# A change to a kernel

A Trainium2 kernel in raw Bass. Each change is traced through the code before it is run; then its result is given, and at the end why.

## The inputs

From the reference program:

~~~python
D_MODEL = 1024
BATCH = 1
SEQ = 512
DEPTH = 1
DN_ALPHA = (2.0 * DEPTH) ** 0.25
DN_BETA = (8.0 * DEPTH) ** -0.25
LN_EPS = 1e-5
NEG = -1e30
BIG = 1e6
POOL_WINDOWS = (2, 4, 8, 16)
POOL_GROUP = D_MODEL // 8
POOL_WIDTH = POOL_GROUP * len(POOL_WINDOWS)
NSA_HEAD_DIM = 64
NSA_HEADS = D_MODEL // 128
NSA_KV_HEADS = 2
NSA_HPG = NSA_HEADS // NSA_KV_HEADS
NSA_WIDTH = NSA_HEADS * NSA_HEAD_DIM
NSA_KV_WIDTH = 3 * 2 * NSA_KV_HEADS * NSA_HEAD_DIM
CMP_LEN = 32
CMP_STRIDE = 16
CMP_HIDDEN = 2 * NSA_HEAD_DIM
SLC_LEN = 64
SLC_TOPN = 8
WIN_LEN = 512
Q_BLOCK = 128
REL_BUCKETS = 32
REL_MAX_DIST = 128
SSD_D_INNER = D_MODEL
SSD_HEAD_DIM = 64
SSD_HEADS = SSD_D_INNER // SSD_HEAD_DIM
SSD_GROUPS = 4
SSD_HPG = SSD_HEADS // SSD_GROUPS
SSD_STATE = 128
SSD_CONV = 4
SSD_CHUNK = 128
SSD_XBC = SSD_D_INNER + 2 * SSD_GROUPS * SSD_STATE
SSD_IN_WIDTH = SSD_D_INNER + SSD_XBC + SSD_HEADS
N_EXPERTS = 16
N_EXPERT_GROUPS = 4
EXPERTS_PER_GROUP = N_EXPERTS // N_EXPERT_GROUPS
~~~

The reference program's inputs, by name, type and shape:

~~~text
x: float32 [1, 512, 1024]
ln0_g: float32 [1024]
ln0_b: float32 [1024]
w_in: float32 [1, 1024, 7976]
pool_w: float32 [1, 4, 128, 128]
pool_scale: float32 [1, 512]
cmp_k_pe: float32 [1, 32, 64]
cmp_k_w1: float32 [1, 2048, 128]
cmp_k_w2: float32 [1, 128, 64]
cmp_v_pe: float32 [1, 32, 64]
cmp_v_w1: float32 [1, 2048, 128]
cmp_v_w2: float32 [1, 128, 64]
rel_bias: float32 [32, 8]
conv_w: float32 [1, 4, 2048]
conv_b: float32 [1, 2048]
dt_bias: float32 [1, 16]
a_log: float32 [1, 16]
d_skip: float32 [1, 16]
ssd_norm_g: float32 [1, 1024]
w_br_pool: float32 [1, 512, 1024]
w_br_nsa: float32 [1, 512, 1024]
w_br_ssd: float32 [1, 1024, 1024]
w_out: float32 [1, 1024, 1024]
ln1_g: float32 [1, 1024]
ln1_b: float32 [1, 1024]
router_w: float32 [1024, 16]
router_b: float32 [16]
exp_w1: float32 [1, 16, 1024, 512]
exp_w3: float32 [1, 16, 1024, 512]
exp_w2: float32 [1, 16, 512, 1024]
ln2_g: float32 [1, 1024]
ln2_b: float32 [1, 1024]
~~~

## The kernel

This version passes the check below. Parts that the changes do not touch are left out, as marked.

~~~python
import math
from contextlib import ExitStack
import numpy as np
import concourse.bass as bass
from concourse import mybir
F32 = mybir.dt.float32
ALU = mybir.AluOpType
ACT = mybir.ActivationFunctionType
AX = mybir.AxisListType
P = 128
T = 512
D = 1024
TB = T // P
# ... lines 14 to 17 left out
HEADS, KVG, HPG, DH = 8, 2, 4, 64
BUCKETS = 32
MAX_DIST = 128
CMP_LEN, CMP_STRIDE = 32, 16
NCMP = (T - CMP_LEN) // CMP_STRIDE + 1
WINDOWS = (2, 4, 8, 16)
SG, SE, SP, SN = 4, 4, 64, 128
SH = SG * SE
NE, DE = 16, 512
FT = DE // P
SPARE = (2 * T - NE) // P
CM_PROJ = 28
# ... lines 30 to 33 left out
C_LN0G, C_LN0B, C_LN1G, C_LN1B, C_PS, C_CW, C_CB, C_NG, C_PEK, C_PEV, C_END = (
# ... lines 35 to 37 left out
R_DTB, R_ALOG, R_DSK, R_RB = 0, 16, 32, 48
def build_program(nc, x, w_cm, w_tm, w_vd, cols, rows, lnrows, fixed, onehot, table, pool_w, w1c_in, w2kv,
                  w_out, w_rt, e13, e2, out, bias_dram, xs_dram, ys_dram):
    with ExitStack() as ctx:
# ... lines 42 to 45 left out
        bank = [ctx.enter_context(nc.psum_tensor(f"bank{i}", [P, 512], F32)) for i in range(8)]
        r_mid = sb("r_mid", [P, 4096 + SLOTS * D + 4096])
        r_h, r_ring, r_qkv = (r_mid[:, a:b] for a, b in ((0, 4096), (4096, 9216), (9216, 13312)))
        r_big = sb("r_big", [P, 6 * 4096])
        r_tmp = sb("r_tmp", [P, 5632])
        r_late = sb("r_late", [P, 6144])
        r_o, r_oT, r_pool = (r_late[:, i * 2048:(i + 1) * 2048] for i in range(3))
        colv = sb("colv", [P, C_END])
        fix = sb("fix", [P, K_END])
        rowv = sb("rowv", [P, 4 * SH])
        small = sb("small", [P, 1280])
        vbd = sb("vbd", [P, KVG, HPG, DH])
        kcT = sb("kcT", [P, NCMP])
        def view(region, off, *dims):
            v = region[:, off:off + int(np.prod(dims))]
            names = "abcde"[:len(dims)]
            if len(dims) == 1:
                return v
            return v.rearrange(f"p ({' '.join(names)}) -> p {' '.join(names)}",
                               **{n: d for n, d in zip(names[1:], dims[1:])})
        hT = view(r_h, 0, KT, T)
        ring = view(r_ring, 0, SLOTS, KT, P)
        h1T = view(r_ring, 0, KT, T)
        zs = view(r_big, 0, TB, D)
        ytok = view(r_big, 4096, TB, D)
        xsT = view(r_big, 8192, 8, T)
        yT = view(r_big, 12288, 8, T)
        bcT = view(r_big, 16384, 8, T)
        strips = view(r_big, 20480, HEADS, T)
        btok = view(r_big, 20480, TB, SG, SN)
        xin = view(r_big, 0, TB, D)
        xnorm = view(r_big, 4096, TB, D)
        wz = [view(r_big, 12288, KT, 512), view(r_big, 4096, KT, 512)]
        wvd = view(r_big, 8192, KT, VD)
        w1c = view(r_big, 16384, 2, 16, P)
        wo = view(r_big, 16384, 2, KT, 512)
        qT = view(r_qkv, 0, 4, T)
        kT = [view(r_qkv, 2048, T), view(r_qkv, 2560, T)]
        vtok = view(r_qkv, 3072, TB, 2, KVG, DH)
        mT = view(r_qkv, 0, KT, T)
        tok2 = view(r_o, 0, 2, KVG, T)
        oacc = view(r_o, 0, TB, HEADS, DH)
        oT = view(r_oT, 0, 4, T)
# ... lines 89 to 94 stand in the diff
        eoff = fix[:, K_EOFF:K_EOFF + NE]
        thr = fix[:, K_THR:K_THR + 3]
        spare_i = fix[:, K_SPI:K_SPI + SPARE]
        lower16 = fix[:, K_LOW16:K_LOW16 + NE * NE].rearrange("p (i j) -> p i j", i=NE)
        lower = fix[:, K_LOW:K_LOW + 16].rearrange("p (i j) -> p i j", i=4)
        invc = fix[:, K_INV:K_INV + 64].rearrange("p (g w) -> p g w", g=4)
        used = [0]
        def sm(*dims):
            n = int(np.prod(dims))
            used[0] += n
            assert used[0] <= 1280
            return view(small, used[0] - n, *dims)
        stats, mv, sdev, rstd = sm(TB, 2, 6), sm(TB, 2), sm(TB), sm(TB)
        dtx, dtm, dte, dt, dta = sm(TB, SH), sm(TB, SH), sm(TB, SH), sm(TB, SH), sm(TB, SH)
        acs, negacs, eacs, decin, cdec = sm(TB, SH), sm(TB, SH), sm(TB, SH), sm(TB, SH), sm(TB, SH)
        expa = sm(SH)
        ngate = sm(TB, 3, HEADS)
        nmax, psums = sm(2, TB, HEADS), sm(2, TB, HEADS)
# ... lines 113 to 119 stand in the diff
        onehot_sb, table_sb = r_tmp[0:BUCKETS + 1, 0:REVN], r_tmp[0:BUCKETS + 1, REVN:REVN + HEADS]
        bias_sb = r_tmp[0:HEADS, 700:700 + REVN]
        w2c = view(r_tmp, 1400, 2, DH)
        hidc = view(r_tmp, 1600, 2, KVG, NCMP)
        poolw = view(r_tmp, 1800, 4, P)
        praw = view(r_tmp, 2320, T + 16)
        pw = [view(r_tmp, 2320 + 528 * (i + 1), T + 16) for i in range(2)]
        pr = view(r_tmp, 3904, T)
# ... lines 128 to 130 left out
        osc = view(r_tmp, 4608, HEADS, DH)
        xdt = [view(r_tmp, 0, D), view(r_o, 0, D)]
        xdd = view(r_tmp, 1024, D)
        xsd = view(r_tmp, 2048, D)
# ... lines 135 to 140 left out
        n1 = view(r_tmp, 0, TB, D)
        wrt = view(r_pool, 0, KT, NE)
        lnr = view(r_late, 0, 2, D)
        ew13 = [view(r, o, 2, KT, DE) for r, o in ((r_big, 0), (r_big, 12288), (r_mid, 0))]
        ew2 = [view(r, o + 8192, FT, D) for r, o in ((r_big, 0), (r_big, 12288), (r_mid, 0))]
        xg = [view(r_late, i * D, D) for i in range(3)]
        xgT = view(r_late, 3 * D, KT, P)
        eout = view(r_late, 4 * D, D)
# ... lines 149 to 155 stand in the diff
        gt, ge = view(r_pool, 704, TB * 4, 4, 4), view(r_pool, 960, TB * 4, 4, 4)
        big16 = view(r_pool, 704, NE, NE)
        rank, gsc, grank, ing = (view(r_pool, 1216, TB * 4, 4), view(r_pool, 1280, TB, 4),
                                 view(r_pool, 1296, TB, 4), view(r_pool, 1312, TB, 4))
        lmax, lsum, wden = view(r_pool, 1328, TB), view(r_pool, 1332, TB), view(r_pool, 1336, TB)
        slot_a, slot_b = view(r_pool, 1340, TB), view(r_pool, 1344, TB)
        cnt, spn, spx = view(r_pool, 1348, NE), view(r_pool, 1364, NE), view(r_pool, 1380, NE)
        slotf, spf = view(r_pool, 1396, TB, 2), view(r_pool, 1404, SPARE + 1)
        thr_gt = view(r_pool, 1412, NE, 3)
# ... lines 165 to 171 stand in the diff
            acs_mm acs_neg acs_exp bt_turned bt_copied xt_turned xt_copied xdt_done xdd_done xsd_done
            seg_mm seg_cap seg_exp seg_done y_mm y_read st_mm st_new y_gated y_sq y_ms y_sd y_norm y_turned yT_done
            gate_mm gate_sig br_mm br_used m_add mT_done mix_mm mix_read rt_mm rt_max rt_exp comb_done
            zero_tile zeroed_x zeroed_y sel_done pos_mm slots_done ld_ln1 tok_dve tok_gp st_h x_turned xT_act xT_dve
            up_mm up_silu hid_done h_turned hidT_done dn_mm out_act out_dve st_y back_a ln2_out""".split()
        S = {n: sem(n) for n in names}
        ld_x = [sem(f"ld_x{i}") for i in range(TB)]
        ld_z = [sem(f"ld_z{i}") for i in range(2)]
        ld_ring = [sem(f"ld_ring{i}") for i in range(SLOTS)]
        ld_w13 = [sem(f"ld_w13_{i}") for i in range(3)]
# ... lines 182 to 188 stand in the diff
            if i < 12:
                return S["act_freed"], i - 1
            return S["conv_sum"], 3 * (i - 11)
        units = [(br, qb, h) for br in range(2) for qb in range(TB) for h in range(HEADS)]
        nvalid = [7 + 8 * qb for qb in range(TB)]
# ... lines 194 to 196 left out
        def _(sp):
# ... lines 198 to 200 left out
            sp.dma_start(colv[:, :], cols).then_inc(S["ld_const"], 16)
            sp.dma_start(rowv[:, :], rows.partition_broadcast(P)).then_inc(S["ld_const"], 16)
            def load_tile(i):
                if i >= SLOTS:
                    sp.wait_ge(S["proj_done"], i - SLOTS + 1)
# ... lines 206 to 209 left out
            sp.dma_start(w1c, w1c_in).then_inc(S["ld_cmp"], 16)
            sp.dma_start(w2c, w2kv).then_inc(S["ld_cmp"], 16)
            sp.dma_start(onehot_sb, onehot).then_inc(S["ld_bias"], 16)
            sp.dma_start(table_sb, table).then_inc(S["ld_bias"], 16)
            for i in range(4, 8):
                load_tile(i)
# ... lines 216 to 226 stand in the diff
            skewed = bass.AP(bias_dram.tensor, 0, [[P * (REVN + 1), HEADS], [REVN + 1, P], [1, REVN]])
# ... lines 228 to 238 stand in the diff
                sp.wait_ge(S["proj_done"], CM_PROJ)
                sp.dma_start(ring[:, s, :, :], w_cm[CM_PROJ + s].rearrange("p (k n) -> p k n", k=KT)
                             ).then_inc(ld_ring[s], 16)
            sp.wait_ge(S["y_mm"], 16)
            for half in range(2):
                sp.dma_start(wo[:, half], w_out[half]).then_inc(S["ld_wo"], 16)
            with sp.Fori(1, KT) as j:
                for s in range(BR_TILES):
# ... lines 247 to 250 left out
                    src = w_cm[bass.ds(CM_PROJ + s + j * BR_TILES, 1), :, :].rearrange("a p (k n) -> (a p) k n", k=KT)
# ... lines 252 to 258 left out
            def load_tokens(tile, buf):
                sp.dma_start(xg[buf], xs_dram[bass.ds(tile * P, P), :]).then_inc(ld_xg[buf], 16)
# ... lines 261 to 284 left out
            n_spare = sp.value_load(spare_info[0:1, SPARE:SPARE + 1], min_val=0, max_val=SPARE)
            with sp.Fori(0, SPARE) as i:
# ... lines 287 to 299 left out
        def _(pe):
            mm = nc.tensor.matmul
            tr = nc.tensor.transpose
            pe.wait_ge(S["ld_const"], 16 * NCONST)
# ... lines 304 to 308 left out
            def proj(i):
                pe.wait_ge(ld_ring[i % SLOTS], 16 * (i // SLOTS + 1))
                if i >= 2:
                    pe.wait_ge(*release(i - 2))
                for k in range(KT):
                    last = mm(bank[i % 2][:, :], ring[:, i % SLOTS, k, :], hT[:, k, :], start=(k == 0), stop=(k == KT - 1))
                last.then_inc(S["proj_done"], 1)
            pe.wait_ge(S["hT_act"], KT // 2)
            pe.wait_ge(S["hT_dve"], KT // 2)
# ... lines 318 to 332 stand in the diff
            for i in range(2):
                mm(bank[6 + i][0:HEADS, 0:REVN // 2], table_sb, onehot_sb[:, i * REVN // 2:(i + 1) * REVN // 2],
                   start=True, stop=True).then_inc(S["bias_mm"], 1)
            pe.wait_ge(S["cmp_hid"], 2)
            for g in range(KVG):
                mm(bank[4][g * DH:(g + 1) * DH, 0:NCMP], w2c[:, 0, :], hidc[:, 0, g, :], start=True, stop=True)
            for g in range(KVG):
                for h in range(HPG):
                    last = mm(bank[5][32 * h:32 * h + NCMP, g * DH:(g + 1) * DH], hidc[:, 1, g, :], w2c[:, 1, :],
                              start=True, stop=True)
            last.then_inc(S["cmp2_mm"], 1)
            pe.wait_ge(S["ld_vd"], 16)
            pe.wait_ge(S["cmp_kc"], 1)
            pe.wait_ge(S["cmp_vc"], HPG)
            for b in range(TB):
# ... lines 348 to 381 stand in the diff
                    pe.wait_ge(S["co_read"], qb)
                for g in range(KVG):
# ... lines 384 to 389 stand in the diff
                n = (qb + 1) * P
                if u >= 3:
                    pe.wait_ge(S["sc_max"], u - 2)
                mm(bank[u % 3][:, 0:n], qT[g * DH:(g + 1) * DH, i, qb * P:(qb + 1) * P], kT[br][g * DH:(g + 1) * DH, 0:n],
# ... lines 394 to 402 left out
            def values(u):
# ... lines 404 to 408 left out
                for kb in range(qb + 1):
                    last = mm(bank[5 + n % 2][:, h * DH:(h + 1) * DH], att_pt[u % 3][:, kb, :], vtok[:, kb, br, h // HPG, :],
                              start=(kb == 0), stop=(kb == qb))
                last.then_inc(S["o_mm"], 1)
            def turn_o(qb):
# ... lines 414 to 416 left out
                for ct in range(4):
                    last = tr(bank[7][:, ct * P:(ct + 1) * P], oacc[:, qb, 2 * ct:2 * ct + 2, :].rearrange("p h d -> p (h d)"), ident)
                last.then_inc(S["o_turned"], 1)
            def z_product(m):
                n, k = divmod(m, KT)
                half, b = divmod(n, TB)
                if k == 0:
                    if b == 0:
                        pe.wait_ge(ld_z[half], 16)
                    if n == 0:
                        pe.wait_ge(S["bias_rows"], 2)
                    else:
                        pe.wait_ge(S["z_silu"], n)
# ... lines 430 to 438 stand in the diff
                    scores(u)
                if 2 <= u < NU + 2:
                    turn(u - 2)
                if u >= 3:
# ... lines 443 to 456 left out
            for n in range(2 * TB):
                c, half = divmod(n, 2)
# ... lines 459 to 462 left out
                for i in range(4):
                    last = tr(bank[2 + n % 2][:, i * P:(i + 1) * P], xsT[:, half * 4 + i, c * P:(c + 1) * P], ident)
                last.then_inc(S["xt_turned"], 1)
            pe.wait_ge(S["decay_a"], 1)
            a_all = dta.rearrange("p c h -> p (c h)")
            mm(bank[4][:, 0:64], tri, a_all, start=True, stop=True)
            mm(bank[4][:, 64:128], ones, a_all, start=True, stop=True).then_inc(S["acs_mm"], 1)
            def seg(n):
# ... lines 471 to 474 left out
                for e in range(SE):
                    h = g * SE + e
                    mm(bank[n % 2][:, e * P:(e + 1) * P], dta[:, c, h:h + 1].to_broadcast([P, P]), tri, start=True, stop=True)
                mm(bank[2 + n % 2][:, 0:P], bcT[:, g, c * P:(c + 1) * P], bcT[:, 4 + g, c * P:(c + 1) * P],
                   start=True, stop=True).then_inc(S["seg_mm"], 1)
            def y_and_state(n):
# ... lines 481 to 494 left out
                if c < TB - 1:
# ... lines 496 to 498 left out
                    mm(stb[:, 0:256], btok[:, c, g, :], xdd[:, g * 256:(g + 1) * 256], start=True, stop=True).then_inc(S["st_mm"], 1)
# ... lines 500 to 638 left out
            n_spare = pe.value_load(spare_info[0:1, SPARE:SPARE + 1], min_val=0, max_val=SPARE)
            with pe.Fori(0, SPARE) as i:
# ... lines 641 to 646 left out
        def _(act):
            ac = nc.scalar.activation
            act.wait_ge(S["ln_stat"], 1)
            ac(sdev, mv[:, :, 1], ACT.Sqrt).then_inc(S["ln_sd"], 1)
            def turned_to(dst, base, g0, b0):
                for k in range(0, KT, 2):
                    act.wait_ge(S["ln_turned"], base + k + 1)
                    ac(dst[:, k, :], bank[k][:, :], ACT.Identity, scale=colv[:, g0 + k:g0 + k + 1],
                       bias=colv[:, b0 + k:b0 + k + 1]).then_inc(S["hT_act"], 1)
            act.wait_ge(S["ld_const"], 16 * NCONST)
            turned_to(hT, 0, C_LN0G, C_LN0B)
            for i in (2, 3):
                act.wait_ge(S["proj_done"], i + 1)
                ac(kT[i - 2], bank[i % 2][:, :], ACT.Copy).then_inc(S["act_freed"], 1)
            for i in range(4, 8):
                act.wait_ge(S["proj_done"], i + 1)
# ... lines 663 to 673 stand in the diff
                i = 8 + g
                act.wait_ge(S["proj_done"], i + 1)
                if g >= 1:
                    act.wait_ge(S["pool_out"], g)
                else:
                    act.wait_ge(S["zeroed"], 3)
                ac(praw[:, 16:], bank[i % 2][:, :], ACT.Copy).then_inc(S["act_freed"], 1)
            def conv_out(i):
# ... lines 682 to 689 stand in the diff
                    act.wait_ge(S["cmp_mm"], 2)
                act.wait_ge(S["proj_done"], 12 + i + 1)
                ac(dst, bank[i % 2][:, :], ACT.Identity, scale=colv[:, C_CW + 48 + i:C_CW + 49 + i],
                   bias=colv[:, C_CB + i:C_CB + i + 1]).then_inc(S["conv_first"], 1)
# ... lines 694 to 709 stand in the diff
                if u >= 3:
                    act.wait_ge(S["p_turned"], u - 2)
                ac(att_p[u % 3][:, 0:n], att_s[u % 3][:, 0:n], ACT.Exp, scale=-1.0, bias=nmax[:, br, qb, h:h + 1],
                   accum_out=psums[:, br, qb, h:h + 1]).then_inc(S["p_done"], 1)
                if u % KT == KT - 1:
# ... lines 715 to 720 stand in the diff
            for n in range(2 * TB):
                c, half = divmod(n, 2)
                act.wait_ge(S["xt_turned"], n + 1)
                ac(ytok[:, c, half * 512:(half + 1) * 512], bank[2 + n % 2][:, :], ACT.Copy).then_inc(S["xt_copied"], 1)
            act.wait_ge(S["acs_neg"], 3)
            for dst, src in ((eacs, acs), (decin, decin), (cdec, cdec)):
                ac(dst, src, ACT.Exp).then_inc(S["acs_exp"], 1)
            for n in range(16):
                act.wait_ge(S["seg_cap"], 4 * (n + 1))
                ac(segd[n % 2], segd[n % 2], ACT.Exp).then_inc(S["seg_exp"], 1)
            for c in range(TB):
                act.wait_ge(S["y_gated"], c + 1)
                for g in range(SG):
                    ac(r_qkv[:, 0:256], ytok[:, c, g * 256:(g + 1) * 256], ACT.Square, accum_out=yss[:, c, g:g + 1]).then_inc(S["y_sq"], 1)
                    act.wait_ge(S["y_sq"], c * SG + g + 1)
            act.wait_ge(S["y_ms"], 1)
            ac(yrt, yrt, ACT.Sqrt).then_inc(S["y_sd"], 1)
            for n in range(2 * TB):
                c, half = divmod(n, 2)
                act.wait_ge(S["y_turned"], n + 1)
                for i in range(4):
                    k = half * 4 + i
                    last = ac(yT[:, k, c * P:(c + 1) * P], bank[6 + n % 2][:, i * P:(i + 1) * P], ACT.Copy, scale=colv[:, C_NG + k:C_NG + k + 1])
                last.then_inc(S["yT_done"], 1)
            def sigmoids(j, first):
                for s in range(3):
# ... lines 747 to 749 left out
                    ac(gsb[s], bank[s][:, :], ACT.Sigmoid).then_inc(S["gate_sig"], 1)
# ... lines 751 to 754 left out
            for b in range(TB):
                act.wait_ge(S["mix_mm"], b + 1)
                for half in range(2):
                    last = ac(n1[:, b, half * 512:(half + 1) * 512], bank[(6, 0)[b % 2] + half][:, :], ACT.Copy)
                last.then_inc(S["mix_read"], 1)
            act.wait_ge(S["ln_stat"], 2)
            ac(sdev, mv[:, :, 1], ACT.Sqrt).then_inc(S["ln_sd"], 1)
            turned_to(h1T, KT, C_LN1G, C_LN1B)
            act.wait_ge(S["rt_max"], 1)
            ac(lg, lg, ACT.Exp).then_inc(S["rt_exp"], 1)
            def tokens_out(k, first=False):
# ... lines 766 to 768 left out
                ac(xgT[:, 0:4, :].rearrange("p k t -> p (k t)"), bank[2][:, :], ACT.Copy).then_inc(S["xT_act"], 1)
            def silu(k, first=False):
# ... lines 771 to 773 left out
                ac(upv, bank[0][:, :], ACT.Silu).then_inc(S["up_silu"], 1)
            def out_half(k, first=False):
# ... lines 776 to 778 left out
                ac(eout[:, 0:512], bank[5][:, :], ACT.Copy).then_inc(S["out_act"], 1)
# ... lines 780 to 794 left out
            n_spare = act.value_load(spare_info[0:1, SPARE:SPARE + 1], min_val=0, max_val=SPARE)
            with act.Fori(0, SPARE) as i:
# ... lines 797 to 801 left out
            ac(sdev, mv[:, :, 1], ACT.Sqrt).then_inc(S["ln_sd"], 1)
        @block.gpsimd
        def _(gp):
            g_ = nc.gpsimd
            g_.memset(praw[:, 0:16], 0.0).then_inc(S["zeroed"], 1)
# ... lines 807 to 813 stand in the diff
            gp.wait_ge(S["ld_const"], 16 * NCONST)
            for g, w in enumerate(WINDOWS):
                gp.wait_ge(S["act_freed"], 6 + g + 1)
                src, span, flip = praw, 1, 0
                while span < w:
                    dst = pw[flip]
                    g_.tensor_tensor(dst[:, 16:], src[:, 16:], src[:, 16 - span:16 - span + T], ALU.add).then_inc(S["gp"], 1)
# ... lines 821 to 823 left out
                g_.tensor_scalar(pr[:, 16:], src[:, 32:], 1.0 / w, None, ALU.mult).then_inc(S["gp"], 1)
                g_.tensor_tensor(pr[:, 0:16], src[:, 16:32], invc[:, g, :], ALU.mult).then_inc(S["gp"], 1)
                step += 2
                gp.wait_ge(S["gp"], step)
                g_.tensor_tensor(poolT[:, g, :], pr, praw[:, 16:], ALU.subtract).then_inc(S["pool_out"], 1)
                gp.wait_ge(S["pool_out"], g + 1)
            for c in range(TB):
                gp.wait_ge(S["xdt_done"], c + 1)
                if c < TB - 1:
                    if c >= 1:
                        gp.wait_ge(S["st_mm"], SG * c)
                    g_.tensor_tensor(xdd.rearrange("p (h d) -> p h d", h=SH), xdt[c % 2].rearrange("p (h d) -> p h d", h=SH),
                                     decin[:, c, :].unsqueeze(2).broadcast_to([P, SH, SP]), ALU.mult).then_inc(S["xdd_done"], 1)
                if c >= 1:
                    gp.wait_ge(S["y_gated"], c)
                g_.tensor_tensor(xsd.rearrange("p (h d) -> p h d", h=SH), ytok[:, c, :].rearrange("p (h d) -> p h d", h=SH),
                                 rowv[:, R_DSK:R_DSK + SH].unsqueeze(2).broadcast_to([P, SH, SP]), ALU.mult).then_inc(S["xsd_done"], 1)
            gp.wait_ge(S["ld_ln1"], 32)
            gp.wait_ge(S["ln_turned"], 2 * KT)
            for b in (2, 3):
                g_.tensor_tensor(n1[:, b, :], n1[:, b, :], lnr[:, 0, :], ALU.mult).then_inc(S["tok_gp"], 1)
                gp.wait_ge(S["tok_gp"], (b - 2) * 2 + 1)
                g_.tensor_tensor(n1[:, b, :], n1[:, b, :], lnr[:, 1, :], ALU.add).then_inc(S["tok_gp"], 1)
# ... lines 847 to 849 left out
            gp.wait_ge(S["zeroed_x"], 16 * (NE + SPARE))
# ... lines 851 to 854 left out
            def store(k):
                gp.wait_ge(S["out_act"], k + 1)
                gp.wait_ge(S["out_dve"], k + 1)
                g_.dma_start(ys_dram[bass.ds(k * P, P), :], eout).then_inc(S["st_y"], 16)
# ... lines 859 to 865 left out
            gp.wait_ge(S["zeroed_y"], 16 * SPARE)
            gp.sem_inc(S["back_a"], 1)
            for b in range(TB):
                for k in range(2):
                    g_.indirect_dma_start(by_token[:, b, k, :], None, ys_dram,
                                          bass.IndirectOffsetOnAxis(ap=slot_no[:, b, k:k + 1], axis=0)).then_inc(ld_back[b], 16)
        @block.vector
        def _(dve):
            v = nc.vector
            chain = [0]
            def then(ins):
                chain[0] += 1
                ins.then_inc(S["dv"], 1)
                dve.wait_ge(S["dv"], chain[0])
            def stats_of(b, halves):
                for i, half in enumerate(halves):
                    last = v.bn_stats(stats[:, b, i, :], half)
# ... lines 883 to 892 left out
            then(v.reciprocal(rstd, sdev))
            for b in range(TB):
                v.tensor_scalar(xnorm[:, b, :], xin[:, b, :], mv[:, b, 0:1], rstd[:, b:b + 1], ALU.subtract, ALU.mult).then_inc(S["ln_norm"], 1)
            def turned_to(dst, base, g0, b0):
                for k in range(1, KT, 2):
                    dve.wait_ge(S["ln_turned"], base + k + 1)
                    v.tensor_scalar(dst[:, k, :], bank[k][:, :], colv[:, g0 + k:g0 + k + 1], colv[:, b0 + k:b0 + k + 1],
                                    ALU.mult, ALU.add).then_inc(S["hT_dve"], 1)
            dve.wait_ge(S["ld_const"], 16 * NCONST)
            turned_to(hT, 0, C_LN0G, C_LN0B)
            for kv in range(2):
                dve.wait_ge(S["proj_done"], kv + 1)
                for g in range(KVG):
                    rows_g = bank[kv][g * DH:(g + 1) * DH, :]
# ... lines 907 to 912 stand in the diff
            dve.wait_ge(S["cmp2_mm"], 1)
            dve.wait_ge(S["zeroed"], 4)
            for h in range(HPG):
                rows_h = slice(32 * h, 32 * h + NCMP)
                v.tensor_copy(vbd[rows_h, :, h, :], bank[5][rows_h, 0:KVG * DH].rearrange("p (g d) -> p g d", g=KVG)).then_inc(S["cmp_vc"], 1)
            for b in range(TB):
                dve.wait_ge(S["vd_mm"], b + 1)
# ... lines 920 to 925 stand in the diff
                for n, back in enumerate((1, 2, 3)):
                    tap = C_CW + (3 - back) * 16 + i
                    if n:
# ... lines 929 to 973 stand in the diff
                    br, qb, h = units[u]
                    n = (qb + 1) * P
                    dve.wait_ge(S["sc_mm"], u + 1)
                    if u >= 3:
                        dve.wait_ge(S["p_done"], u - 2)
                    v.tensor_tensor_reduce(out=att_s[u % 3][:, 0:n], in0=bank[u % 3][:, 0:n], in1=strips[:, h, T - n:T],
                                           scale=-1.0, scalar=3e38, op0=ALU.add, op1=ALU.min,
# ... lines 981 to 988 left out
                if u >= 3 and units[u - 3][2] == HEADS - 1:
# ... lines 990 to 992 left out
                    then(v.reciprocal(psums[:, br, qb, :], psums[:, br, qb, :]))
                    then(v.tensor_tensor(ogate[:, 1 + br, qb, :], psums[:, br, qb, :], ngate[:, qb, 1 + br, :], ALU.mult))
                    dve.wait_ge(S["o_mm"], u - 2)
                    v.tensor_tensor(osc, bank[5 + n % 2][:, :].rearrange("p (h d) -> p h d", h=HEADS),
                                    ogate[:, 1 + br, qb, :].unsqueeze(2).broadcast_to([P, HEADS, DH]), ALU.mult).then_inc(S["o_read"], 1)
                    dve.wait_ge(S["o_read"], n + 1)
                    v.tensor_tensor(oacc[:, qb], oacc[:, qb], osc, ALU.add).then_inc(S["o_acc"], 1)
# ... lines 1000 to 1006 left out
            v.tensor_tensor(flat(decin), bank[4][:, 64:128], flat(acs), ALU.subtract).then_inc(S["acs_neg"], 1)
# ... lines 1008 to 1029 left out
            for n, (c, g) in enumerate(groups):
                if g == 0:
# ... lines 1032 to 1034 left out
                    v.tensor_tensor(xdt[c % 2].rearrange("p (h d) -> p h d", h=SH), ytok[:, c, :].rearrange("p (h d) -> p h d", h=SH),
                                    dt[:, c, :].unsqueeze(2).broadcast_to([P, SH, SP]), ALU.mult).then_inc(S["xdt_done"], 1)
# ... lines 1037 to 1068 left out
            for c in range(TB):
                y4 = ytok[:, c, :].rearrange("p (g d) -> p g d", g=SG)
                v.tensor_tensor(y4, y4, yrs[:, c, :].unsqueeze(2).broadcast_to([P, SG, 256]), ALU.mult).then_inc(S["y_norm"], 1)
# ... lines 1072 to 1092 left out
            for b in range(TB):
                v.tensor_scalar(n1[:, b, :], n1[:, b, :], mv[:, b, 0:1], rstd[:, b:b + 1], ALU.subtract, ALU.mult).then_inc(S["ln_norm"], 1)
# ... lines 1095 to 1104 left out
            v.tensor_tensor(lg, lg_in, b16(lmax), ALU.subtract).then_inc(S["rt_max"], 1)
# ... lines 1106 to 1180 left out
            def out_half(k, first=False):
# ... lines 1182 to 1184 left out
                v.tensor_copy(eout[:, 512:D], bank[6][:, :]).then_inc(S["out_dve"], 1)
# ... lines 1186 to 1250 left out
def kernel(**inputs):
# ... lines 1252 to 1305 left out
    bias_dram = nc.dram_tensor("bias_rows", (HEADS, P * (REVN + 1)), F32, kind="Internal").ap()
    xs_dram, ys_dram = (nc.dram_tensor(n, ((NE + SPARE) * P, D), F32, kind="Internal").ap() for n in ("slots_in", "slots_out"))
# ... lines 1308 to 1310 left out
~~~

## The check

Each version is built for the chip and then run in the instruction-level simulator with its race detector on. The run must end, and the outputs must be finite and agree with the reference within bounds. A version can fail by a data race, a semaphore race, a deadlock, NaN or inf, wrong values, a read of memory that it has not written, or a refusal by the build. The simulator fills memory that was never written with NaN and refuses most reads of bytes that still belong to an earlier tile.

## Change 1, to the kernel above

~~~diff
--- before.py
+++ after.py
@@ -89,6 +89,7 @@
         pcs = view(r_oT, 0, TB, HEADS, 32)
         pct = view(r_oT, 1024, 2, 2, P)
         poolT = view(r_pool, 0, 4, T)
+        blocks = view(r_pool, 0, 2, CMP_LEN // 2, KVG, NCMP)
         ident, tri, cap, aident, ones = (fix[:, k:k + P] for k in (K_ID, K_TRI, K_CAP, K_AID, K_ONE))
         rowok = fix[:, K_ROW:K_ROW + 1]
         eid = fix[:, K_EID:K_EID + NE]
@@ -113,7 +114,6 @@
         ogate = sm(3, TB, HEADS)
         cmax, csum = sm(TB, HEADS), sm(TB, HEADS)
         yss, yrt, yrs = sm(TB, SG), sm(TB, SG), sm(TB, SG)
-        bvec = sm(2)
         slot_wt = sm(TB, 2)
         slot_no = sm(TB, 2).bitcast(mybir.dt.uint32)
         spare_info = sm(SPARE + 1).bitcast(mybir.dt.int32)
@@ -149,7 +149,8 @@
         upv, hidv, hidT = view(r_tmp, 4096, DE), view(r_tmp, 4608, DE), view(r_tmp, 5120, FT, P)
         by_token = view(r_big, 0, TB, 2, D)
         obuf = view(r_mid, 0, TB, D)
-        zrow = view(r_big, 20480, D)
+        zeros = view(r_oT, 1536, 512)
+        zrow = zeros.unsqueeze(1).broadcast_to([P, 2, 512])
         def rv(k, *dims):
             return view(r_pool, 128 + k * 64, *(dims or (TB, NE)))
         prob, score, lg, sel, ssel, comb, pos, over, slot1 = (rv(k) for k in range(9))
@@ -165,7 +166,7 @@
         sp_le = view(r_pool, 1460, SPARE, NE)
         names = """ld_const ld_bias ld_cmp ld_vd ld_strip ld_poolw st_bias ld_wo ld_rt ld_ln st_out
             ln_stat ln_sd ln_rstd ln_norm ln_turned hT_act hT_dve
-            proj_done act_freed dve_freed cmp_mm cmp_pe cmp_hid cmp2_mm cmp_kc cmp_vc bias_mm bias_rows zeroed
+            proj_done act_freed dve_freed cmp_in cmp_mm cmp_hid cmp2_mm cmp_kc cmp_vc bias_mm bias_rows zeroed
             vd_mm vd_used z_mm z_silu pool_in pool_out pool_mm pool_scaled conv_first conv_sum conv_done dv ac gp
             soft_abs soft_ln decay_a gates_e sc_mm sc_max p_done p_turned pt_copied o_mm o_read o_acc o_turned oT_copied
             cs_mm cs_sub cs_exp cs_turned cs_copied co_mm co_read gate_w
@@ -182,7 +183,8 @@
         ld_w2 = [sem(f"ld_w2_{i}") for i in range(3)]
         ld_xg = [sem(f"ld_xg{i}") for i in range(3)]
         ld_back = [sem(f"ld_back{i}") for i in range(TB)]
-        NCONST, DVE_TILES = 3, (0, 1)
+        NCONST = 3
+        CMP_AT = 15
         def release(i):
             if i < 2:
                 return S["dve_freed"], i + 1
@@ -216,11 +218,6 @@
             sp.dma_start(wvd, w_vd).then_inc(S["ld_vd"], 16)
             load_tile(8)
             sp.dma_start(poolw, pool_w).then_inc(S["ld_poolw"], 16)
-            sp.wait_ge(S["zero_tile"], 1)
-            for i in range(NE + SPARE):
-                sp.dma_start(xs_dram[i * P:(i + 1) * P, :], zrow).then_inc(S["zeroed_x"], 16)
-            for i in range(NE, NE + SPARE):
-                sp.dma_start(ys_dram[i * P:(i + 1) * P, :], zrow).then_inc(S["zeroed_y"], 16)
             for i in range(9, 12):
                 load_tile(i)
             sp.wait_ge(S["bias_rows"], 2)
@@ -228,11 +225,17 @@
             sp.dma_start(skewed, bias_sb.unsqueeze(1).broadcast_to([HEADS, P, REVN])).then_inc(S["st_bias"], 16)
             sp.wait_ge(S["st_bias"], 16)
             strip_src = bass.AP(bias_dram.tensor, P - 1, [[REVN, P], [P * (REVN + 1), HEADS], [1, T]])
-            sp.wait_ge(S["zeroed_y"], 16 * SPARE)
-            sp.wait_ge(S["zeroed_x"], 16 * (NE + SPARE))
             sp.dma_start(strips, strip_src).then_inc(S["ld_strip"], 16)
             for i in range(12, CM_PROJ):
                 load_tile(i)
+                if i == 12:
+                    sp.wait_ge(S["zero_tile"], 1)
+                for n in range(2 * (i - 12), 2 * (i - 11)):
+                    if n < NE + SPARE:
+                        sp.dma_start(xs_dram[n * P:(n + 1) * P, :].rearrange("p (a n) -> p a n", a=2), zrow).then_inc(S["zeroed_x"], 16)
+                    elif n < NE + 2 * SPARE:
+                        m = n - SPARE
+                        sp.dma_start(ys_dram[m * P:(m + 1) * P, :].rearrange("p (a n) -> p a n", a=2), zrow).then_inc(S["zeroed_y"], 16)
                 if i in (14, 20):
                     sp.dma_start(wz[i // 20], w_tm[i // 20]).then_inc(ld_z[i // 20], 16)
             for s in range(BR_TILES):
@@ -318,15 +321,10 @@
             for i in range(8):
                 proj(i)
             pe.wait_ge(S["ld_cmp"], 32)
-            pe.wait_ge(S["dve_freed"], 2)
             for kv in range(2):
+                pe.wait_ge(S["cmp_in"], 2 * kv + 2)
                 for l in range(CMP_LEN // 2):
-                    rhs = tok2[:, kv, :, 2 * l:2 * l + CMP_STRIDE * (NCMP - 1) + 1:CMP_STRIDE]
-                    last = mm(bank[2 + kv][:, 0:KVG * NCMP].rearrange("p (g n) -> p g n", g=KVG), w1c[:, kv, l, :], rhs,
-                              start=(l == 0), stop=(l == CMP_LEN // 2 - 1))
-                for l in range(CMP_LEN // 2):
-                    c = (C_PEK, C_PEV)[kv] + l
-                    last = mm(bank[2 + kv][:, 64:65], w1c[:, kv, l, :], colv[:, c:c + 1],
+                    last = mm(bank[2 + kv][:, 0:KVG * NCMP], w1c[:, kv, l, :], blocks[:, kv, l, :, :].rearrange("p g n -> p (g n)"),
                               start=(l == 0), stop=(l == CMP_LEN // 2 - 1))
                 last.then_inc(S["cmp_mm"], 1)
             pe.wait_ge(S["ld_bias"], 32)
@@ -348,34 +346,27 @@
                 for k in range(KT):
                     last = mm(bank[2 + b][:, 0:VD], hT[:, k, b * P:(b + 1) * P], wvd[:, k, :], start=(k == 0), stop=(k == KT - 1))
                 last.then_inc(S["vd_mm"], 1)
-            for i in range(8, CM_PROJ):
-                proj(i)
-            pe.wait_ge(S["ld_poolw"], 16)
-            for g in range(4):
-                pe.wait_ge(S["pool_out"], g + 1)
-                if g == 0:
-                    pe.wait_ge(S["vd_used"], TB)
-                mm(bank[2 + g][:, :], poolw[:, g, :], poolT[:, g, :], start=True, stop=True).then_inc(S["pool_mm"], 1)
-            pe.wait_ge(S["pool_scaled"], 4)
-            for qb in range(TB):
-                nv = nvalid[qb]
+            def cmp_scores(qb):
                 if qb == 0:
                     pe.wait_ge(S["act_freed"], 6)
-                    pe.wait_ge(S["conv_sum"], 48)
                     pe.wait_ge(S["cmp_kc"], 1)
-                if qb >= 2:
-                    pe.wait_ge(S["cs_sub"], qb - 1)
+                    pe.wait_ge(S["vd_used"], TB)
+                else:
+                    pe.wait_ge(S["cs_sub"], qb)
+                nv = nvalid[qb]
                 for h in range(HEADS):
                     g, i = divmod(h, HPG)
-                    last = mm(bank[2 * (qb % 2) + g][:, 32 * h:32 * h + nv], qT[g * DH:(g + 1) * DH, i, qb * P:(qb + 1) * P],
+                    last = mm(bank[2 + g][:, 32 * h:32 * h + nv], qT[g * DH:(g + 1) * DH, i, qb * P:(qb + 1) * P],
                               kcT[g * DH:(g + 1) * DH, 0:nv], start=True, stop=True)
                 last.then_inc(S["cs_mm"], 1)
+            def cmp_turn(qb):
                 pe.wait_ge(S["cs_exp"], qb + 1)
                 if qb >= 1:
                     pe.wait_ge(S["cs_copied"], qb)
                 for g in range(KVG):
                     last = tr(bank[4][:, g * P:(g + 1) * P], pcs[:, qb, g * HPG:(g + 1) * HPG, :].rearrange("p h n -> p (h n)"), ident)
                 last.then_inc(S["cs_turned"], 1)
+            def cmp_values(qb):
                 pe.wait_ge(S["cs_copied"], qb + 1)
                 pe.wait_ge(S["cmp_vc"], HPG)
                 if qb >= 1:
@@ -384,6 +375,16 @@
                     last = mm(bank[5][:, g * 256:(g + 1) * 256], pct[:, qb % 2, g, :], vbd[:, g, :, :].rearrange("p h d -> p (h d)"),
                               start=True, stop=True)
                 last.then_inc(S["co_mm"], 1)
+            for i in range(8, CM_PROJ):
+                proj(i)
+                qb, part = divmod(i - CMP_AT, 3)
+                if 0 <= qb < TB:
+                    (cmp_scores, cmp_turn, cmp_values)[part](qb)
+            pe.wait_ge(S["ld_poolw"], 16)
+            pe.wait_ge(S["co_read"], TB)
+            for g in range(4):
+                pe.wait_ge(S["pool_out"], g + 1)
+                mm(bank[2 + g][:, :], poolw[:, g, :], poolT[:, g, :], start=True, stop=True).then_inc(S["pool_mm"], 1)
             def scores(u):
                 br, qb, h = units[u]
                 g, i = divmod(h, HPG)
@@ -430,9 +431,8 @@
                 last = mm(bank[7][:, :], hT[:, k, b * P:(b + 1) * P], wz[half][:, k, :], start=(k == 0), stop=(k == KT - 1))
                 if k == KT - 1:
                     last.then_inc(S["z_mm"], 1)
-            pe.wait_ge(S["cs_sub"], TB)
-            pe.wait_ge(S["cs_copied"], TB)
-            pe.wait_ge(S["co_read"], TB)
+            pe.wait_ge(S["conv_sum"], 48)
+            pe.wait_ge(S["pool_scaled"], 4)
             NU = len(units)
             for u in range(NU + 3):
                 if u < NU:
@@ -663,11 +663,8 @@
                 ac(qT[:, i - 4, :], bank[i % 2][:, :], ACT.Copy, scale=DH ** -0.5).then_inc(S["act_freed"], 1)
             for kv in range(2):
                 act.wait_ge(S["cmp_mm"], kv + 1)
-                ac(bvec[:, kv:kv + 1], bank[2 + kv][:, 64:65], ACT.Copy).then_inc(S["cmp_pe"], 1)
-            act.wait_ge(S["cmp_pe"], 2)
-            for kv in range(2):
-                ac(hidc[:, kv], bank[2 + kv][:, 0:KVG * NCMP].rearrange("p (g n) -> p g n", g=KVG), ACT.Gelu_apprx_tanh,
-                   bias=bvec[:, kv:kv + 1]).then_inc(S["cmp_hid"], 1)
+                ac(hidc[:, kv], bank[2 + kv][:, 0:KVG * NCMP].rearrange("p (g n) -> p g n", g=KVG),
+                   ACT.Gelu_apprx_tanh).then_inc(S["cmp_hid"], 1)
             act.wait_ge(S["cmp2_mm"], 1)
             ac(kcT[:, :], bank[4][:, 0:NCMP], ACT.Copy).then_inc(S["cmp_kc"], 1)
             for g in range(4):
@@ -682,8 +679,19 @@
                 act.wait_ge(S["conv_sum"], 3 * (i + 1))
                 dst = xsT[:, i, :] if i < 8 else bcT[:, i - 8, :]
                 ac(dst, dst, ACT.Silu).then_inc(S["conv_done"], 1)
+            act.wait_ge(S["soft_abs"], 1)
+            ac(dte, dtm, ACT.Exp, scale=-1.0).then_inc(S["ac"], 1)
+            act.wait_ge(S["ac"], 1)
+            ac(dte, dte, ACT.Ln, bias=1.0).then_inc(S["soft_ln"], 1)
+            ac(expa, rowv[:, R_ALOG:R_ALOG + SH], ACT.Exp).then_inc(S["soft_ln"], 1)
+            ac(ngate, ngate, ACT.Exp, scale=-1.0).then_inc(S["gates_e"], 1)
             for i in range(16):
                 dst = xsT[:, i, :] if i < 8 else bcT[:, i - 8, :]
+                qb, part = divmod(12 + i - CMP_AT, 3)
+                if 0 <= qb < TB and part == 1:
+                    act.wait_ge(S["cs_sub"], qb + 1)
+                    v = pcs[:, qb, :, 0:nvalid[qb]]
+                    ac(v, v, ACT.Exp).then_inc(S["cs_exp"], 1)
                 if i == 0:
                     act.wait_ge(S["vd_mm"], TB)
                 if i == 8:
@@ -694,16 +702,6 @@
                 if i >= 1:
                     conv_out(i - 1)
             conv_out(15)
-            act.wait_ge(S["soft_abs"], 1)
-            ac(dte, dtm, ACT.Exp, scale=-1.0).then_inc(S["ac"], 1)
-            act.wait_ge(S["ac"], 1)
-            ac(dte, dte, ACT.Ln, bias=1.0).then_inc(S["soft_ln"], 1)
-            ac(expa, rowv[:, R_ALOG:R_ALOG + SH], ACT.Exp).then_inc(S["soft_ln"], 1)
-            ac(ngate, ngate, ACT.Exp, scale=-1.0).then_inc(S["gates_e"], 1)
-            for qb in range(TB):
-                act.wait_ge(S["cs_sub"], qb + 1)
-                v = pcs[:, qb, :, 0:nvalid[qb]]
-                ac(v, v, ACT.Exp).then_inc(S["cs_exp"], 1)
             for u, (br, qb, h) in enumerate(units):
                 n = (qb + 1) * P
                 act.wait_ge(S["sc_max"], u + 1)
@@ -715,6 +713,8 @@
                     half, b = divmod(u // KT, TB)
                     act.wait_ge(S["z_mm"], u // KT + 1)
                     ac(zs[:, b, half * 512:(half + 1) * 512], bank[7][:, :], ACT.Silu).then_inc(S["z_silu"], 1)
+            act.wait_ge(S["zeroed_x"], 16 * (NE + SPARE))
+            act.wait_ge(S["zeroed_y"], 16 * SPARE)
             for qb in range(TB):
                 act.wait_ge(S["o_turned"], qb + 1)
                 ac(oT[:, :, qb * P:(qb + 1) * P], bank[7][:, :].rearrange("p (a b) -> p a b", a=4), ACT.Copy).then_inc(S["oT_copied"], 1)
@@ -807,7 +807,7 @@
             g_.memset(pw[0][:, 0:16], 0.0).then_inc(S["zeroed"], 1)
             g_.memset(pw[1][:, 0:16], 0.0).then_inc(S["zeroed"], 1)
             g_.memset(vbd[:, :, :, :], 0.0).then_inc(S["zeroed"], 1)
-            g_.memset(zrow, 0.0).then_inc(S["zero_tile"], 1)
+            g_.memset(zeros, 0.0).then_inc(S["zero_tile"], 1)
             g_.memset(pcs, 0.0).then_inc(S["zeroed"], 1)
             step = 0
             gp.wait_ge(S["zeroed"], 3)
@@ -907,6 +907,14 @@
                     v.tensor_copy(tok2[0:DH, kv, g, :], rows_g)
                     last = v.tensor_copy(tok2[DH:P, kv, g, 0:T - 1], rows_g[:, 1:T])
                 last.then_inc(S["dve_freed"], 1)
+                dve.wait_ge(S["dve_freed"], kv + 1)
+                rows16 = tok2[:, kv].rearrange("p g (n m) -> p g n m", m=CMP_STRIDE)
+                for half in range(2):
+                    c = (C_PEK, C_PEV)[kv] + half * 8
+                    v.tensor_tensor(blocks[:, kv, half * 8:half * 8 + 8].rearrange("p l g n -> p g n l"),
+                                    rows16[:, :, half:half + NCMP, 0:CMP_STRIDE:2],
+                                    colv[:, c:c + 8].unsqueeze(1).unsqueeze(1).broadcast_to([P, KVG, NCMP, 8]),
+                                    ALU.add).then_inc(S["cmp_in"], 1)
             for i in range(2):
                 dve.wait_ge(S["bias_mm"], i + 1)
                 v.tensor_copy(bias_sb[:, i * REVN // 2:(i + 1) * REVN // 2], bank[6 + i][0:HEADS, 0:REVN // 2]).then_inc(S["bias_rows"], 1)
@@ -920,6 +928,46 @@
                 v.tensor_copy(vtok[:, b].rearrange("p r g d -> p (r g d)"), bank[2 + b][:, 0:2 * P])
                 v.tensor_tensor(dtx[:, b, :], bank[2 + b][:, 2 * P:2 * P + SH], rowv[:, R_DTB:R_DTB + SH], ALU.add)
                 v.tensor_copy(ngate[:, b].rearrange("p r h -> p (r h)"), bank[2 + b][:, 2 * P + SH:VD]).then_inc(S["vd_used"], 1)
+            dve.wait_ge(S["vd_used"], TB)
+            v.scalar_tensor_tensor(out=dtm, in0=dtx, scalar=-1.0, in1=dtx, op0=ALU.mult, op1=ALU.max).then_inc(S["soft_abs"], 1)
+            dve.wait_ge(S["soft_ln"], 2)
+            then(v.scalar_tensor_tensor(out=dt, in0=dtx, scalar=0.0, in1=dte, op0=ALU.max, op1=ALU.add))
+            v.scalar_tensor_tensor(out=dta, in0=dt, scalar=-1.0, in1=expa.unsqueeze(1).broadcast_to([P, TB, SH]),
+                                   op0=ALU.mult, op1=ALU.mult).then_inc(S["decay_a"], 1)
+            dve.wait_ge(S["gates_e"], 1)
+            then(v.tensor_scalar(ngate, ngate, 1.0, None, ALU.add))
+            then(v.reciprocal(ngate, ngate))
+            def cmp_scores(qb):
+                nv = nvalid[qb]
+                z0 = T - P - qb * P + CMP_LEN - 1
+                if qb == 0:
+                    dve.wait_ge(S["ld_strip"], 16)
+                    dve.wait_ge(S["zeroed"], 5)
+                dve.wait_ge(S["cs_mm"], qb + 1)
+                s3 = pcs[:, qb, :, 0:nv]
+                for g in range(KVG):
+                    hs = slice(g * HPG, (g + 1) * HPG)
+                    last = v.tensor_tensor(s3[:, hs, :], bank[2 + g][:, 0:256].rearrange("p (h n) -> p h n", h=HEADS)[:, hs, 0:nv],
+                                           strips[:, hs, z0:z0 + CMP_STRIDE * (nv - 1) + 1:CMP_STRIDE], ALU.add)
+                then(last)
+                then(v.tensor_reduce(cmax[:, qb, :], s3, AX.X, ALU.max))
+                v.tensor_tensor(s3, s3, cmax[:, qb, :].unsqueeze(2).broadcast_to([P, HEADS, nv]), ALU.subtract).then_inc(S["cs_sub"], 1)
+            def cmp_turn(qb):
+                dve.wait_ge(S["cs_exp"], qb + 1)
+                then(v.tensor_reduce(csum[:, qb, :], pcs[:, qb, :, 0:nvalid[qb]], AX.X, ALU.add))
+                then(v.reciprocal(csum[:, qb, :], csum[:, qb, :]))
+                gate = ngate[:, qb, 0, :]
+                if qb == 0:
+                    then(v.tensor_scalar(gate, gate, rowok, None, ALU.mult))
+                then(v.tensor_tensor(ogate[:, 0, qb, :], gate, csum[:, qb, :], ALU.mult))
+                dve.wait_ge(S["cs_turned"], qb + 1)
+                if qb >= 2:
+                    dve.wait_ge(S["co_mm"], qb - 1)
+                v.tensor_copy(pct[:, qb % 2].rearrange("p g n -> p (g n)"), bank[4][:, 0:256]).then_inc(S["cs_copied"], 1)
+            def cmp_values(qb):
+                dve.wait_ge(S["co_mm"], qb + 1)
+                v.tensor_tensor(oacc[:, qb], bank[5][:, :].rearrange("p (h d) -> p h d", h=HEADS),
+                                ogate[:, 0, qb, :].unsqueeze(2).broadcast_to([P, HEADS, DH]), ALU.mult).then_inc(S["co_read"], 1)
             for i in range(16):
                 dst = xsT[:, i, :] if i < 8 else bcT[:, i - 8, :]
                 dve.wait_ge(S["conv_first"], i + 1)
@@ -929,45 +977,12 @@
                         dve.wait_ge(S["conv_sum"], 3 * i + n)
                     v.scalar_tensor_tensor(out=dst[:, back:], in0=bank[i % 2][:, 0:T - back], scalar=colv[:, tap:tap + 1],
                                            in1=dst[:, back:], op0=ALU.mult, op1=ALU.add).then_inc(S["conv_sum"], 1)
+                qb, part = divmod(12 + i - CMP_AT, 3)
+                if 0 <= qb < TB:
+                    (cmp_scores, cmp_turn, cmp_values)[part](qb)
             for g in range(4):
                 dve.wait_ge(S["pool_mm"], g + 1)
                 v.tensor_scalar(poolT[:, g, :], bank[2 + g][:, :], colv[:, C_PS + g:C_PS + g + 1], None, ALU.mult).then_inc(S["pool_scaled"], 1)
-            v.scalar_tensor_tensor(out=dtm, in0=dtx, scalar=-1.0, in1=dtx, op0=ALU.mult, op1=ALU.max).then_inc(S["soft_abs"], 1)
-            dve.wait_ge(S["soft_ln"], 2)
-            then(v.scalar_tensor_tensor(out=dt, in0=dtx, scalar=0.0, in1=dte, op0=ALU.max, op1=ALU.add))
-            v.scalar_tensor_tensor(out=dta, in0=dt, scalar=-1.0, in1=expa.unsqueeze(1).broadcast_to([P, TB, SH]),
-                                   op0=ALU.mult, op1=ALU.mult).then_inc(S["decay_a"], 1)
-            dve.wait_ge(S["gates_e"], 1)
-            then(v.tensor_scalar(ngate, ngate, 1.0, None, ALU.add))
-            then(v.reciprocal(ngate, ngate))
-            dve.wait_ge(S["ld_strip"], 16)
-            dve.wait_ge(S["zeroed"], 5)
-            for qb in range(TB):
-                nv = nvalid[qb]
-                z0 = T - P - qb * P + CMP_LEN - 1
-                dve.wait_ge(S["cs_mm"], qb + 1)
-                s3 = pcs[:, qb, :, 0:nv]
-                for g in range(KVG):
-                    hs = slice(g * HPG, (g + 1) * HPG)
-                    last = v.tensor_tensor(s3[:, hs, :], bank[2 * (qb % 2) + g][:, 0:256].rearrange("p (h n) -> p h n", h=HEADS)[:, hs, 0:nv],
-                                           strips[:, hs, z0:z0 + CMP_STRIDE * (nv - 1) + 1:CMP_STRIDE], ALU.add)
-                then(last)
-                then(v.tensor_reduce(cmax[:, qb, :], s3, AX.X, ALU.max))
-                v.tensor_tensor(s3, s3, cmax[:, qb, :].unsqueeze(2).broadcast_to([P, HEADS, nv]), ALU.subtract).then_inc(S["cs_sub"], 1)
-                dve.wait_ge(S["cs_exp"], qb + 1)
-                then(v.tensor_reduce(csum[:, qb, :], s3, AX.X, ALU.add))
-                then(v.reciprocal(csum[:, qb, :], csum[:, qb, :]))
-                gate = ngate[:, qb, 0, :]
-                if qb == 0:
-                    then(v.tensor_scalar(gate, gate, rowok, None, ALU.mult))
-                then(v.tensor_tensor(ogate[:, 0, qb, :], gate, csum[:, qb, :], ALU.mult))
-                dve.wait_ge(S["cs_turned"], qb + 1)
-                if qb >= 2:
-                    dve.wait_ge(S["co_mm"], qb - 1)
-                v.tensor_copy(pct[:, qb % 2].rearrange("p g n -> p (g n)"), bank[4][:, 0:256]).then_inc(S["cs_copied"], 1)
-                dve.wait_ge(S["co_mm"], qb + 1)
-                v.tensor_tensor(oacc[:, qb], bank[5][:, :].rearrange("p (h d) -> p h d", h=HEADS),
-                                ogate[:, 0, qb, :].unsqueeze(2).broadcast_to([P, HEADS, DH]), ALU.mult).then_inc(S["co_read"], 1)
             NU = len(units)
             for u in range(NU + 3):
                 if u < NU:
~~~

### Trace

1. Hunks in order.
 - `blocks`, r_pool 0..1984 (2·16·2·31), over `poolT`. `bvec` goes.
 - `zeros`, r_oT 1536..2048; `zrow` becomes a broadcast of it instead of r_big 20480.
 - `cmp_pe` out, `cmp_in` in; `DVE_TILES` out, `CMP_AT = 15` in.
 - SP: zero fills move into the tile loop 12..27; the two waits before the `strips` load go.
 - PE: compression matmuls read `blocks`; score, turn and value parts interleave with proj 15..26; pool matmuls wait on `co_read`; the waits before attention change.
 - ACT: Gelu without bias; softplus and gate exps precede the conv loop; `cs_exp` moves inside it; `zeroed_x`/`zeroed_y` waits before `oT`.
 - gpsimd: memset of `zeros`.
 - DVE: builds `blocks`; softplus and compressed attention move.

2. Are the `blocks` values right? The old matmul took position 2l+16n, l 0..15, n 0..30. The new add reads `rows16[:, :, half:half + NCMP, 0:CMP_STRIDE:2]`: position 16(n+half)+2m, with l = 8·half+m. For l=0, n=0: 0. For l=9, n=5: 16·6+2 = 98 = 18+80. Last: 16·31+14 = 510. The upper partitions are written only at `0:T - 1`, that is 0..510, so position 511 is not touched. The constant is `colv[:, c:c + 8]` with c = base+8·half, so column base+l, as before. W·(x+pe) equals W·x+W·pe, and the old bias entered Gelu additively. Values agree.

3. Is the add legal? All operands are SBUF starting at partition 0. The input's free dims are g (step 512), n (16), m (2): three. The output is 31, 1, 62; the constant 0, 0, 1. The Trainium skill gives the tensor-tensor layout three 3-D patterns, with partitions held apart, so three free dims fit.

4. Who orders `blocks`? Four copies per kv precede it; the last increments `dve_freed`, and `dve.wait_ge(S["dve_freed"], kv + 1)` stands before the adds. PE waits `cmp_in` at 2 and 4, increments from one engine. `poolT` overwrites those bytes from gpsimd after `act_freed` 7; ACT reaches the seventh only after `cmp_mm` 2 and `cmp2_mm`. So the PE reads are finished, and the overwrite is ordered.

5. Does the `zeros` slot collide? `pcs` takes r_oT 0..1024, `pct` 1024..1536, `zeros` 1536..2048: disjoint and inside 2048. SP waits `zero_tile` at i == 12 before the first fill. Fills: n runs 0..31; SPARE = 1008//128 = 7; n<23 goes to xs (23 fills), n 23..29 to ys with m 16..22 (7 fills). The totals 368 and 112 match the waits. The source view [P,2,512] matches the destination split a=2; a repeated source is allowed. `oT` covers `zeros`, but ACT waits for both totals first.

6. What did the removed SP waits guard? The `strips` load used to overwrite `zrow`; `zrow` no longer lives there. They also ordered ys fills before spare stores by `store(k)`, while gpsimd's own `zeroed_y` wait comes after the stores. Is that order lost? `store` waits `out_act`, which ACT raises only after its `zeroed_y` wait in program order. Order kept. For xs, gpsimd has its own `zeroed_x` wait.

7. Does the interleave deadlock? proj(i) waits `release(i-2)`; proj(14) needs `conv_sum` 3, proj(16) needs 9.
 - Before conv, DVE waits `soft_ln` 2, which ACT issues after four `praw` copies. Those need proj 8..11 and `pool_out` up to 3, with no conv step in them. ACT's `soft_abs` wait needs only DVE past `vd_used`.
 - i=15: PE runs proj(15), then cmp_scores(0). ACT at index 3 issues conv_first 4; DVE does conv 3, then waits `ld_strip`, `zeroed` 5, `cs_mm` 1, and raises `cs_sub` 1.
 - i=16: proj(16) needs 9, already met; cmp_turn(0) waits `cs_exp` 1. ACT at index 4 waits `cs_sub` 1, exponentiates, then issues conv_first 5. DVE does conv 4, then waits `cs_turned` 1. No cycle.
 - i=17: proj(17) needs 12, met after conv 3. cmp_values(0) waits `cs_copied` 1, then DVE's `co_mm` wait is met.
 - Middle, i=21 (qb 2): proj needs 24, that is conv 0..7; DVE does conv 8 only afterwards. cmp_scores(2) needs `cs_sub` 2, from index 6.
 - Last, i=26: qb 3, values; i=27 gives qb 4 and is skipped. ACT exps fall at indices 4, 7, 10, 13: four. `ld_strip` is issued before tile 12, so SP does not hold it back.

8. Banks. Scores now always use 2 and 3: for qb 0 `vd_used` TB releases them, later `cs_sub` qb, raised after both DVE bank reads. Columns end at 32·7+31 = 255. The two row tiles go to different banks. Bank 4 is guarded by `cs_copied` qb; bank 5 by `co_read` qb. Their earlier readers are covered: kcT by `cmp_kc`, vbd by `cmp_vc`, vd by `vd_used`. Proj keeps banks 0 and 1. The skill says matmuls complete in program order, so the one increment per part covers all its matmuls.

9. Waits removed from PE. `vd_used` before the pool matmuls: `co_read` 4 follows it. Pool writes to 2..5 after `co_read` 4, which follows `cs_sub` 4 and `cs_copied` 4 on DVE. Before attention PE waits `conv_sum` 48 (banks 0, 1) and `pool_scaled` 4 (2..5); the dropped `cs_sub`, `cs_copied`, `co_read` are implied. The old `pool_scaled` wait protected banks 2 and 3 from the scores; here the order is reversed, with `co_read` in its place.

10. Memory reuse. `oacc` overwrites `tok2`: DVE waits `co_mm`, downstream of `cmp_in`. `pcs` tail columns are zeroed by gpsimd, reaching PE through DVE's `zeroed` 5, `cs_sub` and `cs_exp`. `pct` at qb 2 waits `co_mm` 1, at qb 3 `co_mm` 2. `bcT` still waits `cmp_mm` 2 over `w1c`. `xsT` still waits `vd_mm` TB over `wvd`.

11. Moved softplus and gates. `dve.wait_ge(S["vd_used"], TB)` precedes the read of `dtx`. ACT's exp of `ngate` follows `soft_abs`, hence all `vd_used`; DVE waits `gates_e` before rewriting it. `ogate` uses `ngate` only after those chained steps. `DVE_TILES` and `bvec` have no other printed use; unprinted lines cannot be judged.

12. Weighing. No printed line shows a fault. The riskiest new access is the fill from `zeros` inside the later `oT` bytes, with the ys fills racing spare stores; `act.wait_ge(S["zeroed_y"], 16 * SPARE)` and its `zeroed_x` twin close both. Next is the cross-engine interleave, which runs through without a cycle. The forecast is that the version will pass.

Verdict before the run: it passes the check (chance of passing: 86 in 100).

### Result

The version passed the check.

## Why change 1 passed

A near version failed with a data race:

~~~text
RaceCondition: Single-core race (core 0)
READ(small) without proper synchronization with prior op WRITE(small) which is DVE instruction #39, but this READ is only synchronized with DVE instructions through #37.
Prior Instruction I-3805 : DVE TensorTensor out=[dt.float32@small_set+64:[[1280, 128], [1, 16]]] in=[dt.float32@bank2_set+256:[[512, 128], [1, 16]], dt.float32@rowv_set:[[64, 128], [1, 16]]] op=AluOpType.add 
[cut]
~~~

From that version to this one (the hunks that bear on the fault; 6 others are left out):

~~~diff
--- before.py
+++ after.py
@@ -929,4 +929,5 @@
                 v.tensor_tensor(dtx[:, b, :], bank[2 + b][:, 2 * P:2 * P + SH], rowv[:, R_DTB:R_DTB + SH], ALU.add)
                 v.tensor_copy(ngate[:, b].rearrange("p r h -> p (r h)"), bank[2 + b][:, 2 * P + SH:VD]).then_inc(S["vd_used"], 1)
+            dve.wait_ge(S["vd_used"], TB)
             v.scalar_tensor_tensor(out=dtm, in0=dtx, scalar=-1.0, in1=dtx, op0=ALU.mult, op1=ALU.max).then_inc(S["soft_abs"], 1)
             dve.wait_ge(S["soft_ln"], 2)
~~~

The weakest place is the softplus block, moved to directly behind the loop that fills `dtx`. Its first instruction reads all of `dtx`, which the Vector engine has only just written. In this version `dve.wait_ge(S["vd_used"], TB)` stands between them. `vd_used` is raised by the `ngate` copy, the third instruction of each trip, so the count TB = 4 follows all four adds.

The near version lacks that wait. Its message names a DVE TensorTensor add into `small_set+64`, 16 wide, reading `bank2_set+256` and `rowv_set`. `stats`, `mv`, `sdev` and `rstd` take 48 + 8 + 4 + 4 = 64 elements, so this is `dtx[:, 0, :]`. The reader's line is cut; it is likely the `soft_abs` instruction.

The rule is in the message and on a skill page: Vector program order does not make a same-engine read-after-write safe; a semaphore does. In the kernel before the change the same instruction came after `dve.wait_ge(S["pool_mm"], g + 1)`, and PE held the first pool matmul until `vd_used` reached TB. Moving the block left that chain behind.

On a chip the near version is not run. In the page's measurements one intervening Vector op removed the stale read, and an `ngate` copy follows each add.

The trace in hindsight. The forecast was right. Step 11 decided it: it quotes `dve.wait_ge(S["vd_used"], TB)` before the read of `dtx`, the line whose absence the near version's message reports. Step 12 ranks the zero fills and the interleave as riskier and does not mention it.

The recounts hold: 23 and 7 fills give 368 and 112, proj(17) needs `conv_sum` 12, proj(21) needs 24.

Step 6 rests partly on left-out lines, since the calls to `store` are not printed. The pass settles, for the simulator only, the doubts over the interleave and the fills, and, for the build too, the doubt over the three-dimension operands of the `blocks` add.

To carry over. When a block moves up to sit right behind its producer on the Vector engine, find which later wait used to order the read, and check that a wait that covers the producer's last write, or an explicit drain, stands between them.
